# A change to a kernel

A Trainium2 kernel in raw Bass. Each change is traced through the code before it is run; then its result is given, and at the end why.

## The inputs

From the reference program:

~~~python
D_MODEL = 1024
BATCH = 1
SEQ = 256
DEPTH = 2
DEC_BATCH = 8
DEC_SEQ = 16
PAST_LEN = 512
CHUNK = 64
Q_BLOCK = 128
HEAD_DIM = 64
H_SB = 6
H_FOX = 6
H_DSA = 6
MIX_W = 6 * 64
IDX_HEADS = 4
IDX_DIM = 64
TOPK_MAX = 256
N_BRANCH = 3
D_FF = 2816
ROPE_THETA = 10000.0
EPS = 1e-6
FFN_RES = 0.5
N_MOD = 9
N_NORM = 6
SPLIT_SIZES = (3 * MIX_W, 3 * MIX_W, H_FOX, 3 * MIX_W, IDX_HEADS * IDX_DIM, IDX_DIM, IDX_HEADS, N_BRANCH * D_MODEL)
N_IN = 9 * MIX_W + H_FOX + IDX_HEADS * IDX_DIM + IDX_DIM + IDX_HEADS + N_BRANCH * D_MODEL
kernel_name = 'hybrid_streaming_sb_fox_dsa_step'
_drawn_inputs = setup_inputs
def setup_inputs(seed: int = 0) -> dict:
    key = jax.random.key(seed)
    ks = jax.random.split(key, 21)
    def nrm(k, shape):
        return jax.random.normal(k, shape, dtype=jnp.float32)
    kv_sb = (DEPTH, DEC_BATCH, PAST_LEN, H_SB, HEAD_DIM)
    kv_fox = (DEPTH, DEC_BATCH, PAST_LEN, H_FOX, HEAD_DIM)
    kv_dsa = (DEPTH, DEC_BATCH, PAST_LEN, H_DSA, HEAD_DIM)
    return {
        'x_prompt': nrm(ks[0], (BATCH, SEQ, D_MODEL)),
        'x_sample': nrm(ks[1], (DEC_BATCH, DEC_SEQ, D_MODEL)),
        'cache_sb_k': nrm(ks[2], kv_sb),
        'cache_sb_v': nrm(ks[3], kv_sb),
        'cache_fox_k': nrm(ks[4], kv_fox),
        'cache_fox_v': nrm(ks[5], kv_fox),
        'cache_fox_logf': jax.nn.log_sigmoid(1.0 + 0.5 * nrm(ks[6], (DEPTH, DEC_BATCH, PAST_LEN, H_FOX))),
        'cache_dsa_k': nrm(ks[7], kv_dsa),
        'cache_dsa_v': nrm(ks[8], kv_dsa),
        'cache_dsa_kidx': nrm(ks[9], (DEPTH, DEC_BATCH, PAST_LEN, IDX_DIM)),
        'c_prompt': nrm(ks[10], (BATCH, D_MODEL)),
        'c_sample': nrm(ks[11], (DEC_BATCH, D_MODEL)),
        'norm_g': 1.0 + 0.05 * nrm(ks[12], (DEPTH, N_NORM, D_MODEL)),
        'w_ada': nrm(ks[13], (DEPTH, D_MODEL, N_MOD * D_MODEL)) * (0.5 * D_MODEL ** -0.5),
        'b_ada': 0.02 * nrm(ks[14], (DEPTH, N_MOD * D_MODEL)),
        'ffn_w_in': nrm(ks[15], (DEPTH, 2, D_MODEL, 2 * D_FF)) * D_MODEL ** -0.5,
        'ffn_w_out': nrm(ks[16], (DEPTH, 2, D_FF, D_MODEL)) * D_FF ** -0.5,
        'w_in': nrm(ks[17], (DEPTH, D_MODEL, N_IN)) * D_MODEL ** -0.5,
        'b_forget': 1.0 + 0.1 * nrm(ks[18], (DEPTH, H_FOX)),
        'w_branch': nrm(ks[19], (DEPTH, N_BRANCH, MIX_W, D_MODEL)) * MIX_W ** -0.5,
        'w_out': nrm(ks[20], (DEPTH, D_MODEL, D_MODEL)) * D_MODEL ** -0.5,
    }
def setup_inputs(seed=0):
    import zlib
    import numpy as np
    out = dict(_drawn_inputs(seed))
    spreads = {}
    factors = {}
    for name, (base, spread) in spreads.items():
        noise = np.random.default_rng([zlib.crc32(name.encode()), seed]).standard_normal(out[name].shape)
        drawn = base * np.exp(spread * noise) if base else spread * noise
        out[name] = __import__('jax').numpy.asarray(drawn.astype(out[name].dtype))
    for name, factor in factors.items():
        out[name] = (out[name] * factor).astype(out[name].dtype)
    return out
~~~

## The kernel

This version passes the check below. Parts that the changes do not touch are left out, as marked.

~~~python
import concourse.bass as bass
from concourse import mybir
from contextlib import ExitStack, contextmanager
ALU = mybir.AluOpType
ACT = mybir.ActivationFunctionType
AXX = mybir.AxisListType.X
F32 = mybir.dt.float32
P = 128
D = 1024
KD = D // P
NPROMPT = 256
NB = 8
# ... lines 13 to 16 left out
DEPTH = 2
# ... lines 18 to 20 left out
NH = 6
HD = 64
NPAIR = NH // 2
MIX = NH * HD
NBR = 3
SB, FOX, DSA = range(NBR)
IH = 4
FF = 2816
NFF = FF // P
NC = 9
NMOD = 9
# ... lines 32 to 50 left out
N_ADA, N_ADA_FIRST = 18, 4
PAIRS = NFF
PLAIN = 3
SEVENS = PAIRS - PLAIN
# ... lines 55 to 62 stand in the diff
R_GATE = R_PROJ + N_PROJ
R_BRANCH = R_GATE + N_GATE - 1
# ... lines 65 to 75 left out
def program(nc, t):
    with ExitStack() as ctx:
# ... lines 78 to 81 left out
        X = sb("X", KD * T)[:, :].rearrange("p (k t) -> p k t", k=KD)
# ... lines 83 to 85 left out
        QR = sb("QR", 12960)
# ... lines 87 to 94 left out
        MOD = [sb(f"MOD{l}", NMOD * KD * NC)[:, :].rearrange("p (m c) -> p m c", c=NC) for l in range(DEPTH)]
        BG = [sb(f"BG{l}", 120) for l in range(DEPTH)]
        MASKS = sb("MASKS", 3 * 2 * NPROMPT)[:, :].rearrange("p (r q k) -> p r q k", r=3, q=2)
# ... lines 98 to 102 left out
        ZERO = sb("ZERO", KEYS)
# ... lines 104 to 108 left out
        AR = sb("AR", P)
        DMB = sb("DMB", 2 * NPROMPT)[:, :].rearrange("p (q k) -> p q k", q=2)
        ST = sb("ST", 64)
# ... lines 112 to 114 left out
        def big(off, n):
            return BIG[:, off:off + n]
# ... lines 117 to 119 left out
        G = big(0, 24 * T).rearrange("p (j t) -> p j t", t=T)
# ... lines 121 to 132 left out
        TO = [QKTR[:, 0:KF * HALF], QBLKR[:, 0:KF * HALF], QKTR[:, KF * HALF:2 * KF * HALF], HR[:, 0:KF * HALF]]
        TO = [x.rearrange("p (k t) -> p k t", t=HALF) for x in TO]
# ... lines 135 to 140 stand in the diff
        XIN = QKTR[:, 0:KD * 512].rearrange("p (k w) -> p k w", w=512)
        XGATE = QKTR[:, 0:KD * MIX].rearrange("p (k w) -> p k w", w=MIX)
# ... lines 143 to 149 left out
        RL, ISC = qr(QX, 1024), qr(QX + 1024, NPROMPT)
# ... lines 151 to 166 left out
        EP, LP = (qr(i * 1536, 1536).rearrange("p (h k) -> p h k", h=NH) for i in (1, 2))
        ZP = [[qr(o, 768).rearrange("p (h k) -> p h k", h=NPAIR) for o in zs] for zs in ((0, 768), (6144, QX + 1536))]
        PTP = qr(3 * 1536, 1536).rearrange("p (h k q) -> p h k q", h=NH, k=2)
        GB = qr(QX, 1536).rearrange("p (h k) -> p h k", h=NH)
# ... lines 171 to 178 left out
        BX = (BX0, BX1)
# ... lines 180 to 185 left out
        def ring(l, r, k, w):
            s = (l * RINGS + r) % 2
            return RING[:, s * 4096:s * 4096 + k * w].rearrange("p (k w) -> p k w", w=w)
        PS = ctx.enter_context(nc.psum_tensor("PS", [P, 8, 512], F32))
# ... lines 190 to 200 left out
        first_full = [sem(f"first_full{i}") for i in range(N_ADA_FIRST)]
        bg_full, bg_ready, bg_free = sem("bg_full"), sem("bg_ready"), sem("bg_free")
        acc_ready, ar_ready, ada_full = sem("acc_ready"), sem("ar_ready"), sem("ada_full")
        mod_ready, mod_free, coef_ready = sem("mod_ready"), sem("mod_free"), sem("coef_ready")
# ... lines 205 to 210 left out
        po_ready, p1o_copied, po_taken, ysum_ready = sem("prodo_ready"), sem("p1o_copied"), sem("prodo_taken"), sem("ysum_ready")
        gu_ready, eg_ready, gu_free, half_used = sem("gu_ready"), sem("eg_ready"), sem("gu_free"), sem("half_used")
        y_ready, y_free = sems("y_ready"), sems("y_free")
        p_ready, p_free = sem("p_ready"), sem("p_free")
# ... lines 215 to 247 left out
        def chained(eng, chain):
            n = [0]
            def begin():
                settle(eng)
                eng.sem_clear(chain)
                n[0] = 0
            def link(ins):
                n[0] += 1
                ins.then_inc(chain, 1)
                eng.wait_ge(chain, n[0])
# ... lines 258 to 261 left out
        def _(sp):
# ... lines 263 to 266 left out
            sp.dma_start(BIG[1:NC, 0:D], t["c_sample"]).then_inc(in_c, 16)
# ... lines 268 to 271 left out
            def ada_weights(dst, a, full):
                w = t["w_ada"][a // N_ADA].rearrange("(k p) n -> p k n", p=P)
                for k in range(0, KD, 4):
                    sp.dma_start(dst[:, k:k + 4, :], w[:, k:k + 4, bass.ds(a % N_ADA * 512, 512)]).then_inc(full, 16)
# ... lines 276 to 288 left out
            def load_in(l, f, i):
                r = R_IN[f] + i - 1
                load(l, r, ffn_in(l, f, ring(l, r, KD, 512), i))
            def load_out(l, f, mp, half):
                r = R_OUT[f] + 2 * mp + half
                w = t["ffn_w_out"][l, f].rearrange("(k p) n -> p k n", p=P)
                if mp < SEVEN_OUT:
                    j, n = SLAB[half]
                    d = ring(l, r, 2 * n, 256)
                    rows = [(d[:, i * n:(i + 1) * n, :], w[:, i * KF + j:i * KF + j + n]) for i in range(2)]
                else:
                    d = ring(l, r, KF, 256)
                    rows = [(d[:, a:b, :], w[:, half * KF + a:half * KF + b]) for a, b in ((0, 6), (6, KF))]
                load(l, r, [(x, y[:, :, bass.ds(mp * 256, 256)]) for x, y in rows])
            def by_k(l, r, w, col, width, k=KD):
                d = ring(l, r, k, width)
# ... lines 305 to 319 stand in the diff
                        i = (n - 1) // 2
                        sp.wait_ge(gu_ready, gu + n + 1)
                        if 1 <= i <= 8:
# ... lines 323 to 329 stand in the diff
                    mp, half = divmod(blk, 2)
                    if half == 0:
                        sp.wait_ge(half_used, l * 8 + f * 4 + mp + 1)
# ... lines 333 to 340 stand in the diff
                        sp.dma_start(XGATE[:, k:k + 4, :], w[:, k:k + 4, COL_GATE:COL_GATE + MIX]).then_inc(xslot_full, 16)
                elif l + 1 < DEPTH:
                    load_first_in(l + 1, 0)
            def first_two_in(l, f):
                b = 3 * l + 2 * f - 1
                if b < 0:
                    sp.wait_ge(acc_ready, 1)
                elif f == 0:
                    sp.wait_ge(half_used, l * 8)
                else:
                    sp.wait_ge(y_ready[1], b * KD + 4)
                load_in(l, f, 1)
                if b < 0:
                    sp.wait_ge(acc_ready, 2)
                else:
                    sp.wait_ge(y_ready[1], b * KD + KD)
# ... lines 357 to 364 left out
            for l in range(DEPTH):
# ... lines 366 to 368 left out
                for i in range(N_PROJ):
# ... lines 370 to 372 left out
                    elif i == 1:
                        sp.wait_ge(y_ready[1], 3 * l * KD + KD)
                    elif i == 2:
                        sp.wait_ge(p_ready, l * 30 + 4)
                    elif i == 3:
# ... lines 378 to 383 left out
                    else:
# ... lines 385 to 390 stand in the diff
                                         t["cache_fox_logf"][l][:, c * P:c * P + P, :].rearrange("b p h -> p b h")).then_inc(gc_full, 16)
# ... lines 392 to 405 left out
                def gates(g):
                    r = R_GATE + g - 1
                    if g <= 2:
                        sp.wait_ge(p_ready, l * 30 + 24 + 3 * g)
# ... lines 410 to 415 stand in the diff
                sp.wait_ge(is_done, l + 1)
# ... lines 417 to 475 left out
        def _(pe):
            def full(l, r):
                n = l * RINGS + r
                pe.wait_ge(slot_full[n % 2], 32 * (n // 2 + 1))
# ... lines 480 to 503 left out
            def ada_unit(w, bank=6, col=0):
                for k in range(KD):
                    for j in range(4):
                        mm = pe.matmul(PS[32 * j:32 * j + 32, bank, col:col + P], CT[:, k, :], w[:, k, j * P:(j + 1) * P],
                                       start=(k == 0), stop=(k == KD - 1))
                mm.then_inc(acc_ready, 1)
            def ada_turned(a):
                pe.wait_ge(ar_ready, a + 1)
                pe.wait_ge(mod_free, a + 1)
                pe.transpose(PS[:, 7, 0:P], AR[:, :], IDENT[:, :]).then_inc(mod_ready, 1)
            def ada_in_turn(a, bank=6, col=0):
                pe.wait_ge(ada_full, 32 * (a - N_ADA_FIRST + 1))
                ada_unit(ADA, bank, col)
            def swiglu_in(l, f):
# ... lines 518 to 524 stand in the diff
                        return XIN, p
                    return ring(l, R_IN[f] + p // 2 - 1, KD, 512), p % 2
# ... lines 527 to 529 left out
                for p in range(3):
# ... lines 531 to 533 left out
                    if p == 2:
                        full(l, R_IN[f])
# ... lines 536 to 559 left out
                for p in range(PLAIN, PAIRS):
# ... lines 561 to 569 left out
                    bank = 3 * ((p + 1) % 2)
                    def product(bank, g, a, x):
                        for k in range(4):
                            mm = pe.matmul(PS[:, bank, GROUP[g]], a[:, k, :], x[:, k, :], start=(k == 0), stop=(k == 3))
                        return mm
                    product(bank, 0, gate[:, lo], H[:, lo, GROUP[0]])
                    product(bank, 1, gate[:, hi], H[:, hi, GROUP[0]]).then_inc(prod_ready, 1)
# ... lines 577 to 580 left out
                    if pending is not None:
                        pe.wait_ge(ar_ready, pending + 1)
                    product(6, 1, sw[:, 1], TH[:, 1]).then_inc(prod_ready, 1)
                    product(bank + 1, 0, sw[:, 0], TH[:, 0])
                    product(bank + 1, 1, up[:, lo], TH[:, 2]).then_inc(prod_ready, 1)
                    product(bank + 2, 0, sw[:, 2], H[:, hi, GROUP[1]])
                    product(bank + 2, 1, up[:, hi], TH[:, 3]).then_inc(gu_ready, 1)
# ... lines 588 to 602 stand in the diff
                for mp in range(SEVEN_OUT):
                    n = fn * SEVEN_OUT + mp
                    for half in range(2):
                        r = R_OUT[f] + 2 * mp + half
                        j, kn = SLAB[half]
                        full(l, r)
                        w = ring(l, r, 2 * kn, 256)
                        a11, a12, a21, a22 = (w[:, i * kn:(i + 1) * kn, m * P:(m + 1) * P] for m in range(2) for i in range(2))
                        s1, s2, s4 = (x[:, 0:kn * P].rearrange("p (k c) -> p k c", c=P) for x in SO[half])
                        t1, t2, t3, t4 = (x[:, j:j + kn, :] for x in TO)
                        b11, b21, b22 = HID[:, j:j + kn, GROUP[0]], HID[:, KF + j:KF + j + kn, GROUP[0]], HID[:, KF + j:KF + j + kn, GROUP[1]]
                        first = half == 0
                        def product(bank, a, x):
                            for k in range(kn):
                                mm = pe.matmul(PS[:, bank, 0:HALF], a[:, k, :], x[:, k, :],
                                               start=(half == 0 and k == 0), stop=(half == 1 and k == kn - 1))
# ... lines 619 to 627 left out
                        if first and mp:
                            pe.wait_ge(po_taken, 3 * n - 2)
# ... lines 630 to 638 stand in the diff
                            pe.wait_ge(po_taken, 3 * n - 1)
                        product(5, s1, t1)
# ... lines 641 to 643 left out
                        if not first:
                            mm.then_inc(y_ready[0], 2)
# ... lines 646 to 650 left out
                        if first and mp:
                            pe.wait_ge(po_taken, 3 * n)
                        product(1, s4, b22).then_inc(so_free, 1)
# ... lines 654 to 678 stand in the diff
                        for k in range(k2):
                            mm = pe.matmul(PS[:, m + 2, 0:HALF], w[:, k, m * P:(m + 1) * P], HID[:, half * k2 + k, GROUP[1]],
                                           start=(half == 0 and k == 0), stop=(half == 1 and k == k2 - 1))
                            if half == 0 and m == 0 and k == 4:
                                sums(2 * b + 1, 0)
                            if half == 0 and m == 0 and k == 9:
                                mean(2 * b + 1, 0)
                            if half == 1 and m == 0 and k == 9 and b < 5:
                                sums(2 * b + 2, 0)
                            if half == 1 and m == 1 and k == 4 and b < 5:
                                mean(2 * b + 2, 0)
                        if half == 1:
# ... lines 691 to 698 stand in the diff
            pe.wait_ge(bg_full, 64)
            for i in range(DEPTH):
# ... lines 701 to 704 left out
            for a in range(N_ADA_FIRST):
                pe.wait_ge(first_full[a], 32)
                ada_unit(ADA_FIRST[a])
                ada_turned(a)
            pe.wait_ge(bg_free, 2)
            for l in range(DEPTH):
# ... lines 711 to 726 left out
                bank = (4, 5, 3)
                pe.wait_ge(xslot_full, 32 * (3 * l + 2))
                for n in GATE_FIRST:
                    if n == 2:
                        pe.wait_ge(y_free[1], 8 * b + 10)
                    for k in range(KD):
                        if n == 0:
                            pe.wait_ge(h_ready[0], 8 * (b + 1) + k + 1)
                        pe.matmul(PS[:, bank[n], 0:HALF], XGATE[:, k, n * P:(n + 1) * P], H[:, k, GROUP[0]],
# ... lines 736 to 744 left out
                for n in GATE_FIRST:
                    for k in range(KD):
                        if n == 0:
                            pe.wait_ge(h_ready[1], 8 * (b + 1) + k + 1)
# ... lines 749 to 756 stand in the diff
                        pe.wait_ge(logf_ready, l + 1)
# ... lines 758 to 760 left out
                        for tt in range(2):
# ... lines 762 to 767 stand in the diff
                        full(l, r)
                    if taken:
                        pe.wait_ge(gate_taken, l * 24 + taken)
                    w = ring(l, r, KD, MIX)
                    for k in range(KD):
                        mm = pe.matmul(PS[:, bank, 0:T], w[:, k, (n % 3) * P:(n % 3 + 1) * P], H[:, k, :],
# ... lines 774 to 949 left out
                for m in range(KD):
# ... lines 951 to 960 left out
                    mm.then_inc(y_ready[0], 1)
                for m in range(KD):
# ... lines 963 to 976 left out
                    mm.then_inc(y_ready[1], 1)
# ... lines 978 to 996 left out
        def _(act):
            begin, link = chained(act, ach)
            A = nc.scalar.activation
            act.wait_ge(in_c, 32)
            A(BIG[0:NC, D:2 * D], BIG[0:NC, 0:D], ACT.Sigmoid).then_inc(c_act, 1)
            for g in range(6):
                act.wait_ge(xt_ready, g + 1)
                ins = A(X[:, 4 * (g % 2):4 * (g % 2) + 4, (g // 2) * P:(g // 2 + 1) * P],
                        PS[:, g % 2, :].rearrange("p (k t) -> p k t", k=4), ACT.Copy)
                ins.then_inc(xt_free, 1)
# ... lines 1007 to 1012 left out
            def rstd(q, g):
                begin()
                act.wait_ge(ms_ready[g], q + 1)
                link(A(VAR[:, GROUP[g]], PS[:, 6 + g, 0:HALF], ACT.Ln, scale=1.0 / D, bias=EPSC[:, :]))
# ... lines 1017 to 1023 stand in the diff
                    A(h, h, ACT.Identity, scale=MOD[l][:, (3 * i + 1) * KD + k, 0:1],
                      bias=MOD[l][:, 3 * i * KD + k, 0:1]).then_inc(h_ready[g], 1)
            def take_y(b, m, g):
                l, i = divmod(b, 3)
                src = PS[:, (m % 2, 2 + (m % 4 if i == 1 else m % 2))[g], 0:HALF]
                gain = MOD[l][:, (3 * i + 2) * KD + m, 0:1]
                act.wait_ge(y_ready[g], 8 * b + m + 1)
                A(SQ[:, m, GROUP[g]], src, ACT.Square).then_inc(sq_ready[g], 1)
                if g == 0:
                    A(Y[:, m, 0:HALF], src, ACT.Identity, scale=gain).then_inc(y_free[0], 1)
                else:
                    A(Y[:, m, HALF:NPROMPT], src[:, 0:NPROMPT - HALF], ACT.Identity, scale=gain)
                    A(Y[:, m, NPROMPT:T], src[:, NPROMPT - HALF:HALF], ACT.Copy).then_inc(y_free[1], 1)
            def scaled_y(b, m):
# ... lines 1038 to 1041 left out
                for g in range(2):
                    act.wait_ge(sq_ready[g], 8 * (2 * b + 1) + m + 1)
                    y = Y[:, m, PROMPT_PART[g]]
                    A(y, y, ACT.Identity, scale=gain).then_inc(y_free[g], 1)
            def swiglu_in(l, f):
# ... lines 1047 to 1055 left out
                for p in range(PLAIN, PAIRS):
                    act.wait_ge(gu_free, gu + p + 2)
                    act.wait_ge(prod_ready, 3 * ((2 * l + f) * SEVENS + p - PLAIN) + 1)
                    A(P1C[:, p % 2, :], PS[:, 3 * ((p + 1) % 2), 0:HALF], ACT.Copy).then_inc(p1_copied, 1)
                    opened(p)
# ... lines 1061 to 1067 stand in the diff
                    if n:
                        act.wait_ge(po_taken, 3 * n - 1)
                    A(P1O, PS[:, 3, 0:HALF], ACT.Copy).then_inc(p1o_copied, 1)
# ... lines 1071 to 1095 left out
            for l in range(DEPTH):
# ... lines 1097 to 1099 left out
                def projected(n):
# ... lines 1101 to 1103 left out
                    if kind < 9:
                        dst = VT[:, kind // 3, tt, :] if kind % 3 == 2 else QK[:, kind // 3, tt, (kind % 3) * MIX:(kind % 3 + 1) * MIX]
                        A(dst, PS[:, n % 3, 0:MIX], ACT.Copy).then_inc(p_free, 1)
                    else:
# ... lines 1108 to 1113 stand in the diff
                def store(name, r, src):
                    cols = slice(0, MIX) if src is VT else slice(MIX, 2 * MIX)
# ... lines 1116 to 1121 left out
                rstd(2 * b + 2, 1)
                modulate_prompt(b + 1, 1, range(KD))
# ... lines 1124 to 1131 stand in the diff
                        link(A(LF[:, 1, :, :], LF[:, 0, :, :], ACT.Abs))
                        link(A(LF[:, 1, :, :], LF[:, 1, :, :], ACT.Exp, scale=-1.0))
                        A(LF[:, 2, :, :], LF[:, 1, :, :], ACT.Ln, bias=1.0).then_inc(logf_exp, 1)
# ... lines 1135 to 1144 left out
                    if n == 22:
# ... lines 1146 to 1148 left out
                        A(VAR[0:NH, 0:NPROMPT], PS[0:NH, 6, 0:NPROMPT], ACT.Copy).then_inc(gt_copied, 1)
# ... lines 1150 to 1160 left out
                for r in range(NBR):
                    for tt in range(TT):
                        for i in range(2):
                            act.wait_ge(qk_ready, l * 18 + (n + 1))
                            src = PS[:, 3 + n % 2, 0:MIX].rearrange("p (a t) -> p a t", a=NPAIR)
                            if tt < 2:
                                A(QKT[:, r, i, :, tt * P:(tt + 1) * P], src, ACT.Copy).then_inc(qk_free, 1)
                            elif i:
                                A(KNT[r], src, ACT.Copy).then_inc(qk_free, 1)
                            else:
# ... lines 1171 to 1173 left out
                                A(QBLK[64:128, r, :, :, NT:2 * NT], src[64:128], ACT.Copy).then_inc(qk_free, 1)
# ... lines 1175 to 1177 left out
                for tt in range(2):
# ... lines 1179 to 1181 left out
                    A(KITP[:, tt * P:(tt + 1) * P], PS[:, 5 + tt, 2 * P:3 * P], ACT.Copy).then_inc(it_free, 1)
# ... lines 1183 to 1185 left out
                for par in range(2):
                    s = slice(64 * par, 64 * par + 64)
                    for h in range(IH):
                        dst = QIP[s, h, :, NT * par:NT * par + NT]
                        src = PS[s, 5, h * P:(h + 1) * P].rearrange("p (i z t) -> p i z t", z=2, t=NT)[:, :, par, :]
                        ins = A(dst, src, ACT.Copy)
                        if par == 0 or h < IH - 1:
                            link(ins)
                ins.then_inc(it_free, 1)
# ... lines 1195 to 1198 left out
                A(KIT[64:128, :, PAST:KEYS], src[64:128, :, 1, :], ACT.Copy).then_inc(it_free, 1)
                take_gate(GATE_INDEX[2], 2)
                for bp in range(4):
                    act.wait_ge(it_ready, l * 8 + (5 + bp))
                    A(KIT[:, bp, 0:PAST], PS[:, 5 + bp % 2, :], ACT.Copy).then_inc(it_free, 1)
# ... lines 1204 to 1214 left out
                def exponentials(it):
# ... lines 1216 to 1220 left out
                    if r == SB:
                        for i in range(2):
                            link(A(LP[:, i * NPAIR:(i + 1) * NPAIR, :], z[i], ACT.Sigmoid, scale=-1.0))
                        for i in range(2):
                            ins = A(EP[:, i * NPAIR:(i + 1) * NPAIR, :], z[i], ACT.Sigmoid)
                            if i == 0:
                                link(ins)
                    else:
                        for h in range(NH):
                            ins = A(EP[:, h, :], z[h // NPAIR][:, h % NPAIR, :], ACT.Exp, bias=ST[:, p + h:p + h + 1],
# ... lines 1231 to 1233 left out
                    ins.then_inc(e_ready, 1)
# ... lines 1235 to 1238 left out
                for it in range(6):
                    r = it // 2
                    for g in range(3):
                        act.wait_ge(pt_ready, l * 18 + (3 * it + g + 1))
                        A(PTP[:, 2 * g:2 * g + 2, :, :], PS[:, 5 + (3 * it + g) % 2, :].rearrange("p (h k q) -> p h k q", h=2, k=2),
                          ACT.Copy).then_inc(pt_copied, 1)
# ... lines 1245 to 1247 left out
                    A(OT[:, 3 * r:3 * r + 3, (it % 2) * P:(it % 2 + 1) * P],
                      PS[:, 7, 0:MIX].rearrange("p (a q) -> p a q", a=NPAIR), ACT.Copy).then_inc(po_copied, 1)
# ... lines 1250 to 1252 left out
                def turned_keys(s):
# ... lines 1254 to 1257 left out
                    A(KT[s % 2][:, :, PAST:KEYS], KNT[r][:, :, b * NT:(b + 1) * NT], ACT.Copy).then_inc(kt_free, 1)
# ... lines 1259 to 1274 left out
                begin()
# ... lines 1276 to 1280 left out
                for m in range(KD):
                    g = G[:, m::KD, :]
# ... lines 1283 to 1289 stand in the diff
                take_y(b, 0, 1)
# ... lines 1291 to 1307 left out
            def taken_out(tt):
                for g in range(2):
                    n = 2 * tt + g
                    act.wait_ge(xt_ready, 6 + n + 1)
                    A(YOUT[:, tt * D + g * 512:tt * D + g * 512 + 512], PS[:, g, :], ACT.Copy).then_inc(xt_free, 1)
# ... lines 1313 to 1337 left out
        def _(dve):
            begin, link = chained(dve, vch)
# ... lines 1340 to 1389 left out
            def post_norm(b, g):
# ... lines 1391 to 1395 left out
                begin()
                for k in range(KD + 1):
# ... lines 1398 to 1400 left out
                    if k:
                        dve.wait_ge(vch, k)
# ... lines 1403 to 1411 stand in the diff
                V.tensor_tensor(MOD[l][:, m * 4:m * 4 + 4, :], PS[:, 7, 0:P].rearrange("p (m c) -> p m c", c=32)[:, :, 0:NC],
                                BG[l][:, m * 4:m * 4 + 4][..., None].to_broadcast([P, 4, NC]), ALU.add).then_inc(mod_free, 1)
            def coefficients(l, parts, a):
                begin()
                dve.wait_ge(mod_free, a + 2)
                for i, z in parts:
                    m = (3 * i + 1 + z) * KD
                    gain = BG[l][:, 72 + (2 * i + z) * KD:72 + (2 * i + z + 1) * KD][..., None].to_broadcast([P, KD, NC])
                    mod = MOD[l][:, m:m + KD, :]
                    if z == 0:
                        link(V.scalar_tensor_tensor(out=mod, in0=mod, scalar=1.0, in1=gain, op0=ALU.add, op1=ALU.mult))
                    else:
                        link(V.scalar_tensor_tensor(out=mod, in0=mod, scalar=(1.0 if i == 1 else 0.5), in1=gain,
                                                    op0=ALU.mult, op1=ALU.mult))
# ... lines 1426 to 1432 stand in the diff
                    for g in range(2):
                        dve.wait_ge(h_ready[g], 8 * (b + 1) + KD)
                    begin()
# ... lines 1436 to 1442 left out
                def weight_sums(p):
                    n = l * RINGS + R_IN[f] + p // 2 - 1
                    dve.wait_ge(slot_full[n % 2], 32 * (n // 2 + 1))
                    w, jj, sw = ring(l, R_IN[f] + p // 2 - 1, KD, 512), p % 2, SW[:, p % 2]
# ... lines 1447 to 1457 left out
                for p in range(PAIRS):
# ... lines 1459 to 1485 left out
                        V.tensor_tensor(HID[:, p, :], out[:, T:2 * T], FT[:, p % 2, :], ALU.mult).then_inc(gu_free, 1)
# ... lines 1487 to 1493 stand in the diff
                    if p + 2 < PAIRS and p >= 2:
# ... lines 1495 to 1502 stand in the diff
                begin()
# ... lines 1504 to 1508 left out
                ins = V.tensor_tensor(t2, b22, t1, ALU.subtract)
                if j + n == SLAB[1][0]:
                    ins.then_inc(to_ready, 1)
                else:
                    ins.then_inc(vch, 1)
                    dve.wait_ge(vch, 3)
            def out_weight_sums(l, f, q):
# ... lines 1516 to 1521 left out
                w = ring(l, R_OUT[f] + q, 2 * kn, 256)
                a11, a12, a21, a22 = (w[:, i * kn:(i + 1) * kn, m * P:(m + 1) * P] for m in range(2) for i in range(2))
                s1, s2, s4 = (x[:, 0:kn * P].rearrange("p (k c) -> p k c", c=P) for x in SO[q % 2])
                begin()
# ... lines 1526 to 1528 left out
                V.tensor_tensor(s2, s1, a11, ALU.subtract).then_inc(vch, 1)
                dve.wait_ge(vch, 3)
# ... lines 1531 to 1538 stand in the diff
                    V.tensor_tensor(TO[3][:, j:j + n, :], HID[:, KF + j:KF + j + n, GROUP[0]], TO[1][:, j:j + n, :],
# ... lines 1540 to 1555 stand in the diff
                    out = qr(2 * mp * T, 2 * T)
                    begin()
                    dve.wait_ge(p1o_copied, n + 1)
                    dve.wait_ge(po_ready, 3 * n + 2)
                    V.tensor_tensor(out[:, 0:HALF], PS[:, 4, 0:HALF], P1O, ALU.add).then_inc(po_taken, 1)
# ... lines 1561 to 1566 left out
                    V.tensor_tensor(out[:, 3 * HALF:4 * HALF], PS[:, 5, 0:HALF], U43O[:, GROUP[1]], ALU.add).then_inc(po_taken, 1)
                    dve.wait_ge(y_ready[1], 8 * b + 2 * mp + 2)
                    V.tensor_tensor(out[:, HALF:3 * HALF].rearrange("p (g t) -> p g t", g=2), PS[:, 1:3, 0:HALF],
                                    U43O.rearrange("p (g t) -> p g t", g=2), ALU.add).then_inc(po_taken, 1)
                    dve.wait_ge(po_taken, 3 * n + 3)
                    dve.sem_inc(ysum_ready, 1)
                    if mp:
                        for m in (2 * mp - 2, 2 * mp - 1):
# ... lines 1575 to 1585 stand in the diff
                if b < 5:
# ... lines 1587 to 1592 left out
                if b < 5:
                    begin()
# ... lines 1595 to 1620 left out
            for i in range(DEPTH):
                ins = V.tensor_copy(BG[i][:, :], PS[:, 3, i * P:i * P + 120])
            ins.then_inc(bg_free, 1)
# ... lines 1624 to 1632 left out
            for l in range(DEPTH):
# ... lines 1634 to 1657 left out
                begin()
                link(V.memset(GX[0:48, KEYS - 1:KEYS], 0.0))
# ... lines 1660 to 1665 stand in the diff
                for qt in range(2):
                    begin()
# ... lines 1668 to 1671 left out
                    for h in range(1, IH):
                        ins = V.scalar_tensor_tensor(out=ISC, in0=by_parity(RL, h, IH, 256), scalar=w[:, h:h + 1],
                                                     in1=ISC, op0=ALU.mult, op1=ALU.add)
                        link(ins)
# ... lines 1676 to 1693 left out
                def biased(it):
                    r, qt = it // 2, it % 2
                    Z = ZP[it % 2]
# ... lines 1697 to 1701 left out
                    for z in range(2):
                        S = PS[:, 2 * z:2 * z + 2, :].rearrange("p b (h k) -> p (b h) k", h=2)[:, 0:NPAIR, :]
                        bias = (MASKS[:, 0, qt, :], None, DMB[:, qt, :])[r]
                        bias = GB[:, z::2, :] if r == FOX else bias[:, None, :].to_broadcast([P, NPAIR, NPROMPT])
# ... lines 1706 to 1719 left out
                def probs(it):
                    Z = ZP[it % 2]
                    p = 24 * (it % 2)
                    dve.wait_ge(e_ready, l * 6 + (it + 1))
                    if it // 2 == SB:
# ... lines 1725 to 1727 left out
                        for z in range(2):
                            e = EP[:, z * NPAIR:(z + 1) * NPAIR, 0:NPROMPT - 1]
                            ins = V.tensor_tensor(e, e, Z[z][:, :, 0:NPROMPT - 1], ALU.mult)
                            if z == 0:
                                link(ins)
                    else:
                        link(V.reciprocal(ST[:, p + 16:p + 16 + NH], ST[:, p + 8:p + 8 + NH]))
                        ins = V.tensor_tensor(EP, EP, ST[:, p + 16:p + 16 + NH][..., None].to_broadcast([P, NH, NPROMPT]), ALU.mult)
                    ins.then_inc(p_done, 1)
# ... lines 1737 to 1779 left out
                def step(s):
# ... lines 1781 to 1787 left out
                    bias = (ZERO if r == SB else BX[s % 2])[0:96, :].rearrange("p (s k) -> p s k", s=2)
# ... lines 1789 to 1880 left out
~~~

## The check

Each version is built for the chip and then run in the instruction-level simulator with its race detector on. The run must end, and the outputs must be finite and agree with the reference within bounds. A version can fail by a data race, a semaphore race, a deadlock, NaN or inf, wrong values, a read of memory that it has not written, or a refusal by the build. The simulator fills memory that was never written with NaN and refuses most reads of bytes that still belong to an earlier tile.

## Change 1, to the kernel above

~~~diff
--- before.py
+++ after.py
@@ -55,8 +55,10 @@
 KF = NFF // 2
 SLAB = [(0, 6), (6, 5)]
 SEVEN_OUT = 3
-ADA_IN = [3, 5, 6, 8, 9, 11, 12, 14, 15, 17, 18, 20]
-ADA_LAST = [17, 35]
+ADA_PAIR = {(0, 0): (4, 7, 10, 13, 16, 19), (0, 1): (5, 9, 13, 17), (1, 0): (4, 7, 10, 13, 16, 19), (1, 1): ()}
+ADA_BASE = {(0, 0): N_ADA_FIRST, (0, 1): N_ADA, (1, 0): N_ADA + N_ADA_FIRST, (1, 1): 2 * N_ADA}
+ADA_TILE = (6, 9, 12, 15, 18, 21, 24, 27)
+COEF_NORM, COEF_GAIN = (1, 2, 3, 4, 5, 6), (2, 3, 3, 5, 6, 6)
 R_IN = [0, 0]
 R_OUT = [R_IN[0] + N_IN - 1, 0]
 R_PROJ = R_OUT[0] + N_OUT
@@ -135,6 +137,7 @@
         P1O, U2O, U43O = HR[:, 2112:2304], HR[:, 2304:2496], HR[:, 2496:2880]
         TH = OTR[:, 0:4 * 768].rearrange("p (v k t) -> p v k t", v=4, k=KD // 2)
         ADA = qr(8192, KD * 512).rearrange("p (k w) -> p k w", w=512)
+        ADAP = big(5120, KD * 512).rearrange("p (k w) -> p k w", w=512)
         ADA_FIRST = [RING[:, 0:4096], RING[:, 4096:8192], qr(8192, 4096), big(4096, 4096)]
         ADA_FIRST = [a.rearrange("p (k w) -> p k w", w=512) for a in ADA_FIRST]
         BGR = [big(8192 + i * P, P) for i in range(DEPTH)]
@@ -305,15 +308,19 @@
                 h = k // 2
                 return [(d[:, a:b, :], w[:, a:b, bass.ds(col, width)]) for a, b in ((0, h), (h, k))]
             def next_ada(l, f, n):
-                a = ADA_LAST[f] + 1 - (N_ADA, N_ADA - N_ADA_FIRST)[f == 0] + n
-                if l == 0 and a <= ADA_LAST[f]:
+                a = ADA_BASE[l, f] + n
+                if n < len(ADA_PAIR[l, f]):
                     sp.wait_ge(acc_ready, a)
                     ada_weights(ADA, a, ada_full)
+            def proj_ada(l, n):
+                a = l * N_ADA + N_ADA - len(ADA_TILE) + n
+                sp.wait_ge(acc_ready, a)
+                ada_weights(ADAP, a, ada_full)
             def swiglu_weights(l, f):
                 gu = l * 44 + f * 22
                 n_ada = 0
-                if l == 0 and f:
-                    sp.wait_ge(y_ready[1], 16)
+                if ADA_PAIR[l, f] and f:
+                    sp.wait_ge(y_ready[1], (3 * l + 2) * KD)
                 next_ada(l, f, 0)
                 for n in range(PAIRS):
                     if n % 2 == 1:
@@ -323,7 +330,7 @@
                             load_in(l, f, i + 2)
                         elif i > 8:
                             load_out(l, f, 0, i - 9)
-                    if n in ADA_IN:
+                    if n in ADA_PAIR[l, f]:
                         n_ada += 1
                         next_ada(l, f, n_ada)
                 for blk in range(6):
@@ -333,8 +340,6 @@
                     else:
                         sp.wait_ge(y_ready[1], (3 * l + 2 * f) * KD + 2 * mp + 2)
                     load_out(l, f, mp + 1, half)
-                    n_ada += 1
-                    next_ada(l, f, n_ada)
                 if f == 0:
                     w = t["w_in"][l].rearrange("(k p) n -> p k n", p=P)
                     for k in range(0, KD, 4):
@@ -385,6 +390,10 @@
                         d = ring(l, r, KD, NIDX + NH)
                         load(l, r, [(d[:, :, 0:NIDX], w[:, :, COL_IDX:COL_IDX + NIDX]),
                                     (d[:, :, NIDX:NIDX + NH], w[:, :, COL_F:COL_F + NH])])
+                    if i == 1:
+                        proj_ada(l, 0)
+                    elif i >= 4:
+                        proj_ada(l, i - 3)
                     if i == 4:
                         for c in range(PC):
                             sp.dma_start(LFC[:, c * 48:c * 48 + 48].rearrange("p (b h) -> p b h", b=NB),
@@ -410,6 +419,7 @@
                     else:
                         sp.wait_ge(gate_ready, l * 24 + 3 * (g - 1))
                     load(l, r, by_k(l, r, w, COL_GATE + g * MIX, MIX))
+                proj_ada(l, 7)
                 for g in range(1, 4):
                     gates(g)
                 sp.wait_ge(g_stored, l * 32 + 32)
@@ -518,7 +528,7 @@
                 b = 3 * l + 2 * f - 1
                 e = b + 1
                 gu = l * 44 + f * 22
-                a = (N_ADA_FIRST, N_ADA)[f]
+                a = ADA_BASE[l, f]
                 pending = None
                 def pair_weights(p):
                     if p < 2:
@@ -588,15 +598,15 @@
                     if pending is not None:
                         ada_turned(pending)
                         pending = None
-                    if l == 0 and p in ADA_IN:
+                    if p in ADA_PAIR[l, f]:
                         pe.wait_ge(u2_ready, n + 1)
                         ada_in_turn(a)
                         pending = a
                         a += 1
+                if ADA_PAIR[l, f]:
+                    pe.wait_ge(mod_free, a + 1)
             def swiglu_out(l, f):
                 b = 3 * l + 2 * f
-                a = (N_ADA_FIRST, N_ADA)[f] + len(ADA_IN)
-                pending = None
                 k2 = NFF // 2
                 gu = l * 44 + f * 22
                 fn = 2 * l + f
@@ -630,9 +640,6 @@
                         mm = product(4, a12, b21)
                         if not first:
                             mm.then_inc(po_ready, 1)
-                        if pending is not None:
-                            ada_turned(pending)
-                            pending = None
                         pe.wait_ge(so_ready, n * 2 + half + 1)
                         pe.wait_ge(to_ready, 3 * fn + (1 if first else 3))
                         if first and mp:
@@ -654,25 +661,19 @@
                         if first:
                             pe.wait_ge(to_ready, 3 * fn + 2)
                         product(2, a22, t4).then_inc(*((half_used, 1) if first else (y_ready[1], 2)))
-                        if l == 0 and a <= ADA_LAST[f]:
-                            pe.wait_ge(mod_free, a + 1)
-                            ada_in_turn(a, 7, P)
-                            pending = a
-                            a += 1
                 taken = 3 * (fn + 1) * SEVEN_OUT
                 rs = [R_OUT[f] + 6 + half for half in range(2)]
-                for m in range(2):
-                    pe.wait_ge(po_taken, taken - 1 + m)
-                    for half in range(2):
-                        if m == 0:
-                            full(l, rs[half])
-                        w = ring(l, rs[half], k2, 256)
+                for half in range(2):
+                    full(l, rs[half])
+                    w = ring(l, rs[half], k2, 256)
+                    for m in range(2):
+                        if half == 0:
+                            pe.wait_ge(po_taken, taken - 1 + m)
                         for k in range(k2):
                             mm = pe.matmul(PS[:, m, 0:HALF], w[:, k, m * P:(m + 1) * P], HID[:, half * k2 + k, GROUP[0]],
                                            start=(half == 0 and k == 0), stop=(half == 1 and k == k2 - 1))
-                    mm.then_inc(y_ready[0], 1)
-                    if m == 0 and pending is not None:
-                        ada_turned(pending)
+                        if half == 1:
+                            mm.then_inc(y_ready[0], 1)
                 for half in range(2):
                     w = ring(l, rs[half], k2, 256)
                     for m in range(2):
@@ -691,8 +692,6 @@
                             mm.then_inc(y_ready[1], 1)
                     if half == 0:
                         mm.then_inc(half_used, 1)
-                if l == 0:
-                    pe.wait_ge(mod_free, ADA_LAST[f] + 2)
             for g in range(2):
                 sums(0, g)
                 mean(0, g)
@@ -749,8 +748,17 @@
                         mm = pe.matmul(PS[:, bank[n], GROUP[1]], XGATE[:, k, n * P:(n + 1) * P], H[:, k, GROUP[1]],
                                        start=(k == 0), stop=(k == KD - 1))
                     mm.then_inc(gate_ready, 1)
+                a, pending = l * N_ADA + N_ADA - len(ADA_TILE), None
                 for n in range(2, 30):
                     project(n)
+                    if pending is not None:
+                        ada_turned(pending)
+                        pending = None
+                    if n in ADA_TILE:
+                        pe.wait_ge(mod_free, a + 1)
+                        ada_in_turn(a, 7, P)
+                        pending = a
+                        a += 1
                     if n == 20:
                         pe.wait_ge(gate_taken, l * 24 + 3)
                         pe.wait_ge(gc_full, l * 64 + 64)
@@ -762,6 +770,7 @@
                             mm = pe.transpose(PS[0:NH, 6, tt * P:(tt + 1) * P], LF[:, 0, tt, :], IDENT[:, :])
                         mm.then_inc(gt_ready, 1)
                 pe.wait_ge(p_free, l * 30 + 30 + 3)
+                pe.wait_ge(mod_free, a + 1)
                 def gate_tile(n, bank, taken):
                     r = R_GATE + n // 3 - 1
                     if n % 3 == 0:
@@ -1017,7 +1026,7 @@
                 A(RSTD[:, GROUP[g]], VAR[:, GROUP[g]], ACT.Exp, scale=-0.5).then_inc(rstd_ready[g], 1)
             def modulate_prompt(e, g, ks):
                 l, i = divmod(e, 3)
-                act.wait_ge(coef_ready, (1, 2, 3, 4, 4, 4)[e])
+                act.wait_ge(coef_ready, COEF_NORM[e])
                 for k in ks:
                     act.wait_ge(hs_ready[g], 8 * e + k + 1)
                     h = H[:, k, PROMPT_PART[g]]
@@ -1061,7 +1070,7 @@
             def take_ffn(l, f):
                 b = 3 * l + 2 * f
                 nc.scalar.preload_act_table_set("natural_log_exp_and_others")
-                act.wait_ge(coef_ready, (2, 3, 3, 4, 4, 4)[b])
+                act.wait_ge(coef_ready, COEF_GAIN[b])
                 for mp in range(SEVEN_OUT):
                     n = (2 * l + f) * SEVEN_OUT + mp
                     act.wait_ge(po_ready, 3 * n + 1)
@@ -1108,6 +1117,15 @@
                         begin()
                         link(A(IDX[:, tt, :], PS[:, n % 3, 0:NIDX], ACT.Copy))
                         A(FREG[:, tt, 0:NH], PS[:, n % 3, NIDX:NIDX + NH], ACT.Copy).then_inc(p_free, 1)
+                def conditioned(a):
+                    m = a % N_ADA * 4
+                    act.wait_ge(mod_ready, a + 1)
+                    begin()
+                    for j in range(4):
+                        ins = A(MOD[l][:, m + j, :], PS[:, 7, 32 * j:32 * j + NC], ACT.Identity, bias=BG[l][:, m + j:m + j + 1])
+                        if j < 3:
+                            link(ins)
+                    ins.then_inc(mod_free, 1)
                 def take_gate(n, bank):
                     act.wait_ge(gate_ready, l * 24 + (n + 1))
                     A(G[:, n, :], PS[:, bank, 0:T], ACT.Copy).then_inc(gate_taken, 1)
@@ -1124,8 +1142,17 @@
                 projected(1)
                 for n in GATE_FIRST:
                     take_gate(n, (4, 5, 3)[n])
+                a, pending = l * N_ADA + N_ADA - len(ADA_TILE), None
                 for n in range(2, 30):
                     projected(n)
+                    if pending is not None:
+                        conditioned(pending)
+                        pending = None
+                    if n in ADA_TILE:
+                        act.wait_ge(acc_ready, a + 1)
+                        A(AR[:, :], PS[:, 7, P:2 * P], ACT.Copy).then_inc(ar_ready, 1)
+                        pending = a
+                        a += 1
                     if n == 11:
                         act.wait_ge(logf_arg, l + 1)
                         begin()
@@ -1283,7 +1310,7 @@
                     A(g, g, ACT.Sigmoid).then_inc(gate_open, 1)
                 b = 3 * l + 1
                 nc.scalar.preload_act_table_set("natural_log_exp_and_others")
-                act.wait_ge(coef_ready, (2, 3, 3, 4, 4, 4)[b])
+                act.wait_ge(coef_ready, COEF_GAIN[b])
                 for m in range(KD):
                     take_y(b, m, 0)
                 rstd(2 * b + 1, 0)
@@ -1403,9 +1430,9 @@
                         x = X[:, k - 1, GROUP[g]]
                         V.tensor_tensor(x, x, Y[:, k - 1, GROUP[g]], ALU.add).then_inc(x_ready[g], 1)
                 dve.wait_ge(x_ready[g], 8 * b + 16)
-            def ada_rows(a, col=None):
+            def ada_rows(a):
                 dve.wait_ge(acc_ready, a + 1)
-                V.tensor_copy(AR[:, :], PS[:, 6, 0:P] if col is None else PS[:, 7, col:col + P]).then_inc(ar_ready, 1)
+                V.tensor_copy(AR[:, :], PS[:, 6, 0:P]).then_inc(ar_ready, 1)
             def ada_columns(a):
                 l, m = divmod(a, N_ADA)
                 dve.wait_ge(mod_ready, a + 1)
@@ -1426,7 +1453,7 @@
                 dve.sem_inc(coef_ready, 1)
             def swiglu_in(l, f):
                 gu = l * 44 + f * 22
-                a = (N_ADA_FIRST, N_ADA)[f]
+                a = ADA_BASE[l, f]
                 pending = None
                 b = 3 * l + 2 * f - 1
                 def token_sums():
@@ -1487,7 +1514,7 @@
                     if pending is not None:
                         ada_columns(pending)
                         pending = None
-                    if l == 0 and p in ADA_IN:
+                    if p in ADA_PAIR[l, f]:
                         ada_rows(a)
                         pending = a
                         a += 1
@@ -1495,8 +1522,10 @@
                         weight_sums(p + 2)
                     if p == PAIRS - 2:
                         out_weight_sums(l, f, 0)
-                if l == 0 and f == 0:
-                    coefficients(0, ((0, 1), (1, 0)), a - 1)
+                if f == 0:
+                    coefficients(l, ((0, 1), (1, 0)), a - 1)
+                elif l + 1 < DEPTH:
+                    coefficients(l + 1, ((0, 0),), a - 1)
                 dve.wait_ge(gu_free, gu + 25)
             def hidden_sums(l, f, j, n):
                 dve.wait_ge(gu_free, l * 44 + f * 22 + KF + j + n + 3)
@@ -1531,8 +1560,6 @@
                 V.tensor_tensor(s4, a12, s2, ALU.subtract).then_inc(so_ready, 1)
             def swiglu_out(l, f):
                 b = 3 * l + 2 * f
-                a = (N_ADA_FIRST, N_ADA)[f] + len(ADA_IN)
-                pending = None
                 fn = 2 * l + f
                 hidden_sums(l, f, KF - 1, 1)
                 for j, n in SLAB:
@@ -1540,16 +1567,8 @@
                                     ALU.subtract).then_inc(to_ready, 1)
                 for q in range(2 * SEVEN_OUT):
                     mp, half = divmod(q, 2)
-                    if pending is not None:
-                        ada_rows(pending, P)
                     if q + 1 < 2 * SEVEN_OUT:
                         out_weight_sums(l, f, q + 1)
-                    if pending is not None:
-                        ada_columns(pending)
-                        pending = None
-                    if l == 0 and a <= ADA_LAST[f]:
-                        pending = a
-                        a += 1
                     if half == 0:
                         continue
                     n = fn * SEVEN_OUT + mp
@@ -1575,11 +1594,6 @@
                             scale_y(b, m)
                 for m in (2 * SEVEN_OUT - 2, 2 * SEVEN_OUT - 1):
                     scale_y(b, m)
-                if pending is not None:
-                    ada_rows(pending, P)
-                    ada_columns(pending)
-                if l == 0:
-                    coefficients(f, (((1, 1), (2, 0), (2, 1)), [(i, z) for i in range(3) for z in range(2)])[f], ADA_LAST[f])
             def boundary(b):
                 sums(2 * b + 1, 0)
                 post_norm(b, 0)
@@ -1660,6 +1674,7 @@
                 reverse_scan(GX[0:48, 0:KEYS - 1], GS[0:48, 1:KEYS], ZERO[0:48, 1:KEYS], 0).then_inc(g_ready, 1)
                 link(V.memset(RSTD[0:NH, NPROMPT - 1:NPROMPT], 0.0))
                 reverse_scan(RSTD[0:NH, 0:NPROMPT - 1], VAR[0:NH, 1:NPROMPT], ZERO[0:NH, 1:NPROMPT], 0).then_inc(g_ready, 1)
+                coefficients(l, ((1, 1), (2, 0), (2, 1)), (l + 1) * N_ADA - 1)
                 dve.wait_ge(qk_free, l * 18 + 20)
                 dve.wait_ge(stored, l * 208 + 208)
                 V.memset(QIP, 0.0).then_inc(qip_zero, 1)
~~~

### Trace

**Step 1: the diff in order.**
- Constants: ADA_IN and ADA_LAST are replaced by ADA_PAIR, ADA_BASE, ADA_TILE, COEF_NORM and COEF_GAIN.
- A new view `ADAP = big(5120, KD * 512)`, BIG columns 5120 to 9216.
- SP: `next_ada` is reindexed, `proj_ada` added. The y_ready wait is generalised, loads in the output blocks are dropped, and proj_ada calls sit at i == 1, at i >= 4 and before the gates.
- PE swiglu_in: units at p in ADA_PAIR for both layers (banks 6 and 7), with a closing mod_free wait.
- PE swiglu_out: units removed; the plain-block loop turned to half-outer, m-inner (banks 0 and 1); the closing wait removed.
- PE projections: units in bank 7 columns P:2P at tiles 6 to 27, a turn one tile later, and a mod_free wait after the loop.
- ACT: new coefficient thresholds; `conditioned` writes MOD; AR is copied from bank 7.
- DVE: `ada_rows` loses its column argument, coefficients move, and the swiglu_out parts go.

**Step 2: unit numbers.** (0,0) has six entries from base 4: units 4..9. Layer 0 projections start at 0+18-8 = 10: units 10..17. (0,1) gives 18..21. (1,0) has base 22: 22..27. Layer 1 projections start at 18+18-8 = 28: 28..35. Every unit from 4 to 35 appears once, in increasing order.

**Step 3: ada_full across two buffers.** Could two loads share the count? PE waits `32 * (a - N_ADA_FIRST + 1)`; each load adds 2×16. Unit 10 wants 224, and loads 4..10 give 7×32 = 224. Load a first waits `acc_ready` ≥ a, so unit a-1 has finished, and it had waited for load a-1 in full. One load is in flight at a time.

**Step 4: coefficients.** The opening one gives coef_ready 1. After swiglu_in(0,0), a-1 = 9: parts (0,1) and (1,0) use MOD columns 16..23 and 32..39, and units 0..9 filled 0..39. Count 2. In the layer 0 mix, columns 40..47, 56..63 and 64..71 need unit 17, and the wait is mod_free 17+2 = 19. Count 3. After (0,1), MOD[1] columns 8..15 need unit 19, and a-1 = 21 covers it. Count 4. Then (1,0) gives 5 and the second mix 6. COEF_NORM (1,2,3,4,5,6) suits e = 0..5. For COEF_GAIN: b=0 needs 2; b=1 and b=2 need 3; b=3 needs 5; b=4 and b=5 need 6. All match.

**Step 5: mod_free and ar_ready with two incrementers.** DVE increments for pair units, ACT for projection units. Could increments swap? PE waits mod_free a+1 before `ada_turned(a)`, and mod_ready a+1 gates the increment for a. A total order follows. ACT's `conditioned` links its first three writes and increments on the fourth, so one increment stands for all four.

For AR: ACT overwrites it for unit 10 after acc_ready 11. PE issued unit 10 after `pe.wait_ge(mod_free, a + 1)` = 11, so transpose 9 had been read out. DVE's write for unit 18 follows acc_ready 19, raised after transpose 17, since matmuls complete in program order.

**Step 6: bank 7 in the projections.** Unit at n=6 writes columns 128..255; ACT reads them and raises ar_ready; PE at n=7 waits for that, then transposes into columns 0..127. ACT reads at n=7 and raises mod_free; PE's unit at n=9 waits for it. No engine pair overlaps there. The last unit, n=27, is turned at 28, and `pe.wait_ge(mod_free, a + 1)` follows the loop.

Earlier users: rstd reads `PS[:, 6 + g, ...]`, so bank 7 for g=1. The gate tiles waited h_ready[1] through the last k, which modulation raises after that read. `project(n)` is read from banks n%3. The targets of the n == 20 block are shown only as bank 6; its other lines are left out.

**Step 7: ADAP memory.** G is BIG 0..9216, so ADAP covers G tiles 13 (part) to 23. Tiles 0..2 end at column 1152. Later G writes follow gate_ready from `gate_tile`, issued by PE after all eight units, so their order is closed by `take_gate`'s wait.

Earlier contents: HID's placement is left out. The first load follows `sp.wait_ge(y_ready[1], 3 * l * KD + KD)`, reached when the whole FFN output has been multiplied. Other residents of those columns during projection, if any, are in left-out lines.

**Step 8: SP, PE and ACT for a cycle.** `gates` waits p_ready 27 and 30 for two alternating slots, so N_PROJ is 10. Proj_ada indices are then 0, 1..6 (i = 4..9) and 7: eight in all. First trip: load 0 at i=1 needs unit 9, long done. At i=4 SP waits unit 0 at tile 6, whose load is out. The middle trip, i=6, loads index 3, needed at tile 15; it waits unit 2 at tile 12. Slot reuse implies about p_ready 15, below tile 15's unit, though that exact line is hidden. At the end, index 7 waits unit 6 (tile 24) and serves tile 27, ahead of gates(1). Lines 392 to 405 between them are left out.

ACT at n waits acc_ready after `projected(n)`, and PE needs ACT's AR only at n+1. DVE's new coefficients wait needs ACT at tile 28 only. No cycle appears.

**Step 9: pair loop.** SP at n=4 waits acc_ready 5, unit 4 at p=4; the ring load for p=4 was one of the first two. At n=19, n_ada = 6 is not < 6, so nothing loads. (1,1) has length 0 and skips. PE turns unit 9 at p=20 and waits mod_free 11; DVE runs `ada_columns` at p=20, giving 11. Bank 6 stays guarded by `pe.wait_ge(ar_ready, pending + 1)` and u2_ready.

For (1,0), ADA at qr(8192) is reloaded after acc_ready 22, so unit 21 has read it.

**Step 10: turned plain block.** Half 0 runs m=0 in bank 0 after po_taken taken-1, then m=1 in bank 1 after taken; half 1 continues both. Start is at half 0, k 0 of each bank, stop at half 1. The Trainium skill's PSUM page confines a first-matmul clear to one bank, so interleaving two banks keeps both sums. y_ready[0] still rises twice, m=0 first, each after its own sum. DVE's reads that raise po_taken do not need those increments. half_used stays in the second group.

**Step 11: operands and values.** ACT adds `BG[l][:, m + j:m + j + 1]`, a [P,1] bias, to transposed columns 32j..32j+8, the same rows that `ada_columns` used. BG reaches ACT through PE's bg_free wait and then acc_ready. ACT reads fp32 PSUM, which is legal. DVE reads ACT's MOD columns after mod_free 19 or 37.

**Step 12: weighing.** No fault is met in the printed lines. The riskiest new access is the ADAP DMA into BIG columns 5120 to 9216, closed before by y_ready[1] and after by gate_ready; hidden residents of BIG and hidden SP waits are what remains. The forecast is a pass.

Verdict before the run: it passes the check (chance of passing: 78 in 100).

### Result

The version failed with a data race.

~~~text
RaceCondition: Single-core race (core 0)
READ(QR) without proper synchronization with prior op WRITE(QR) which is Activation instruction #182, but this READ is only synchronized with Activation instructions through #179.
Prior Instruction I-12501 : ACT Activation wait:S[p_ready]>=10 out=[dt.float32@QR_set+9216:[[12960, 128], [1, 384]]] in=[dt.float32@PS_set:[[4096, 128], [1, 384]], 0, 1, 0] func=ActivationFunctionType.Copy  update:S[p_free]++1
Current Instruction I-2838 :  PE Matmult out=[dt.float32@PS_set+3712:[[4096, 32], [1, 128]]] in=[dt.float32@QR_set+9216:[[12960, 128], [1, 128]], dt.float32@CT_set+64:[[256, 128], [1, 32]]] start_tensor_calc=False stop_tensor_calc=False tile_size=(128, 32) tile_position=(0, 0) 
~~~

## Trying a fix

The message has a PE matmul reading QR+9216, while ACT's projection copy writes 384 columns there, ordered only through Activation #179. The matmul writes PS+3712 = 7 * 512 + 128, bank 7 column P, and reads CT+64, so k = 2 at 32 columns each. Then 9216 - 2 * 512 = 8192: its weights come from `ADA = qr(8192, ...)`.

The change made `proj_ada` load `ADAP`, BIG 5120, but its new call `ada_in_turn(a, 7, P)` still reaches `ada_unit(ADA, bank, col)`. The `ada_full` wait counts the ADAP load and protects nothing in ADA, which projected tiles overwrite.

The repair must name ADAP for projection units and keep the wait. The pair-loop units are loaded into ADA, so the projection call is the place; no other printed call has the slip.

~~~diff
--- before.py
+++ after.py
@@ -757,5 +757,6 @@
                     if n in ADA_TILE:
                         pe.wait_ge(mod_free, a + 1)
-                        ada_in_turn(a, 7, P)
+                        pe.wait_ge(ada_full, 32 * (a - N_ADA_FIRST + 1))
+                        ada_unit(ADAP, 7, P)
                         pending = a
                         a += 1
~~~

PE now reads the buffer that SP filled, behind the same `ada_full` count, and SP reloads it only after `acc_ready` reports the unit finished. No count or allocation changes. The risk is a fault hidden behind this early race: another resident of BIG columns 5120 to 9216 during the projections, or a left-out SP wait that orders loads badly. The printed waits before the first load and before later G writes look sufficient, so a pass is likelier than not. Chance of passing: 77 in 100.

The patched version passed the check.

The pass confirms that projection units read `ADAP` behind the `ada_full` count, with no second fault that the check reports; the patched version was not run on a chip. It cures the fault and gives up no overlap and no part of the change. The pass also answers the forecast's two doubts, other residents of BIG and left-out SP waits, as far as the check sees. No other printed call needs mending.

## Why change 1 failed

The deciding rule is from the code: a consumer must read the buffer that its awaited load filled. Before the change the rule held by itself. After the opening units, `ADA` was the only staging buffer, and the units that read it ran inside the two FFN parts. The wait `pe.wait_ge(mod_free, ADA_LAST[f] + 2)` closed them before the projections.

A chip would be harmed: even with order added, PE would multiply bytes of QR instead of the loaded weights, so MOD would be wrong (not run).

The trace in hindsight. No step asked which buffer PE reads for units 10 to 17. Step 3 raised "ada_full across two buffers" but checked only the count (224 = 7·32) and took it that the unit read the buffer just loaded. Step 7 followed the DMA into ADAP and G's later writes, and counted on the eight units as its readers without opening the read. Step 6 covered the bank 7 output and not the weight operand. Step 12 then named the ADAP DMA as the riskiest access, although nothing read ADAP. Its statement that no fault is met in the printed lines is false, since `ada_unit(ADA, bank, col)` is printed.

Searching the diff for ADAP finds its definition and the load, and no matmul. That absence was enough to open `ada_in_turn`, which the diff leaves alone.

The counts of steps 2, 3 and 9 hold on recount. Step 4's coefficient counts hold too, but its statement that MOD[1] columns 8..15 need unit 19 is false: at four columns a unit from unit 18, units 20 and 21 fill them, and the wait for a-1 = 21 covers both with no unit to spare. The patched version keeps all these counts and passes, so the pass forecast failed on the missing operand check alone.

To carry over. When a change adds a second staging buffer under an existing load semaphore, look for the reader of the new name and open the helper that does the read. A correct wait count says nothing about which buffer the helper has fixed inside it.
